# A change to a kernel

A Trainium2 kernel in Tile. Each change is traced through the code before it is run; then its result is given, and at the end why.

## The inputs

From the reference program:

~~~python
D_MODEL = 2048
BATCH = 1
SEQ = 256
DEPTH = 1
D_MIX = D_MODEL
HEAD_DIM = 128
N_Q_HEADS = 8
N_KV_HEADS = 2
GROUP = N_Q_HEADS // N_KV_HEADS
ATTN_W = N_Q_HEADS * HEAD_DIM
LRU_W = D_MIX - ATTN_W
LRU_BLOCKS = 8
LRU_BW = LRU_W // LRU_BLOCKS
LRU_C = 8.0
CONV_W = 4
CONV_LEFT = 2
D_FF = 5632
PLE_DIM = 256
GRID_W = 64
ROPE_THETA = 10000.0
AXIS_DIM = HEAD_DIM // 2
Q_BLOCK = 128
EPS = 1e-6
IN_COLS = ATTN_W + 2 * N_KV_HEADS * HEAD_DIM + 2 * LRU_W
kernel_name = "hymba_style_bidir_attn_rglru_macaron_layer"
_drawn_inputs = setup_inputs
def setup_inputs(seed: int = 0) -> dict:
    key = jax.random.key(seed)
    ks = jax.random.split(key, 32)
    f32 = jnp.float32
    def w(k, shape, fan_in, gain=1.0):
        return jax.random.normal(k, shape, f32) * (gain * fan_in ** -0.5)
    def gain(k, shape):
        return jnp.ones(shape, f32) + 0.01 * jax.random.normal(k, shape, f32)
    a0 = jax.random.uniform(ks[20], (DEPTH, 2, LRU_W), f32, 0.9, 0.999)
    sg = a0 ** (1.0 / LRU_C)
    lam = jnp.log(sg) - jnp.log1p(-sg)
    return {
        "x": jax.random.normal(ks[0], (BATCH, SEQ, D_MODEL), f32),
        "p": jax.random.normal(ks[1], (DEPTH, BATCH, SEQ, PLE_DIM), f32),
        "norm_ffn1": gain(ks[2], (DEPTH, D_MODEL)),
        "w1_ffn1": w(ks[3], (DEPTH, D_MODEL, D_FF), D_MODEL),
        "w3_ffn1": w(ks[4], (DEPTH, D_MODEL, D_FF), D_MODEL),
        "w2_ffn1": w(ks[5], (DEPTH, D_FF, D_MODEL), D_FF),
        "norm_mix": gain(ks[6], (DEPTH, D_MODEL)),
        "w_in": w(ks[7], (DEPTH, D_MODEL, IN_COLS), D_MODEL),
        "q_norm": gain(ks[8], (DEPTH, HEAD_DIM)),
        "k_norm": gain(ks[9], (DEPTH, HEAD_DIM)),
        "conv_w": w(ks[10], (DEPTH, CONV_W, LRU_W), CONV_W),
        "conv_b": 0.01 * jax.random.normal(ks[11], (DEPTH, LRU_W), f32),
        "lru_wa": w(ks[12], (DEPTH, 2, LRU_BLOCKS, LRU_BW, LRU_BW), LRU_BW),
        "lru_ba": 0.01 * jax.random.normal(ks[13], (DEPTH, 2, LRU_BLOCKS, LRU_BW), f32),
        "lru_wi": w(ks[14], (DEPTH, 2, LRU_BLOCKS, LRU_BW, LRU_BW), LRU_BW),
        "lru_bi": 0.01 * jax.random.normal(ks[15], (DEPTH, 2, LRU_BLOCKS, LRU_BW), f32),
        "lru_lambda": lam,
        "w_out": w(ks[16], (DEPTH, D_MIX, D_MODEL), D_MIX),
        "norm_ffn2": gain(ks[17], (DEPTH, D_MODEL)),
        "w1_ffn2": w(ks[18], (DEPTH, D_MODEL, D_FF), D_MODEL),
        "w3_ffn2": w(ks[19], (DEPTH, D_MODEL, D_FF), D_MODEL),
        "w2_ffn2": w(ks[21], (DEPTH, D_FF, D_MODEL), D_FF),
        "norm_ple": gain(ks[22], (DEPTH, D_MODEL)),
        "w_ple_gate": w(ks[23], (DEPTH, D_MODEL, D_MODEL), D_MODEL),
        "w_ple_proj": w(ks[24], (DEPTH, PLE_DIM, D_MODEL), PLE_DIM),
        "norm_final": gain(ks[25], (D_MODEL,)),
    }
def setup_inputs(seed=0):
    import zlib
    import numpy as np
    out = dict(_drawn_inputs(seed))
    spreads = {}
    factors = {'norm_ffn1': 8.0,
     'norm_mix': 8.0,
     'q_norm': 35.146,
     'k_norm': 35.557,
     'lru_ba': 64.0,
     'lru_bi': 49.407,
     'norm_ffn2': 200.0,
     'norm_ple': 200.0,
     'norm_final': 161.505,
     'p': 29.903,
     'conv_b': 8.0,
     'w_ple_gate': 46.456,
     'w_ple_proj': 29.737}
    for name, (base, spread) in spreads.items():
        noise = np.random.default_rng([zlib.crc32(name.encode()), seed]).standard_normal(out[name].shape)
        drawn = base * np.exp(spread * noise) if base else spread * noise
        out[name] = __import__('jax').numpy.asarray(drawn.astype(out[name].dtype))
    for name, factor in factors.items():
        out[name] = (out[name] * factor).astype(out[name].dtype)
    return out
~~~

## The kernel

This version passes the check below.

~~~python
import math
from contextlib import contextmanager
import numpy as np
import concourse.bass as bass
import concourse.tile as tile
from concourse import mybir
from concourse.masks import make_identity
from concourse._compat import with_exitstack
F32 = mybir.dt.float32
F32R = mybir.dt.float32r
AF = mybir.ActivationFunctionType
ALU = mybir.AluOpType
AX = mybir.AxisListType
PSUM = bass.MemoryType.PSUM
P = 128
D = 2048
S = 256
NH = S // P
FF = 5632
C = 512
NKD = D // P
NFC = FF // C
EPS = 1e-6
HD = 128
GRID_W = 64
THETA = 10000.0
O_G1, O_GM, O_G2, O_GP = 0, 16, 32, 48
O_BA, O_BI, O_LAM, O_CW, O_CB = 64, 80, 96, 112, 144
N_PAR = 152
@with_exitstack
def hymba_layer(ctx, tc, xT, x, pT, w1a, w3a, w2a, win, lruw, wout, w1b, w3b, w2b,
                wgate, wple, par, qkg, rope, gfin, out):
    nc = tc.nc
    const = ctx.enter_context(tc.tile_pool(name="const", bufs=1))
    wraw = ctx.enter_context(tc.tile_pool(name="wraw", bufs=3))
    wspl = ctx.enter_context(tc.tile_pool(name="wspl", bufs=4))
    act = ctx.enter_context(tc.tile_pool(name="act", bufs=4))
    mid = ctx.enter_context(tc.tile_pool(name="mid", bufs=19))
    tok = ctx.enter_context(tc.tile_pool(name="tok", bufs=7))
    sml = ctx.enter_context(tc.tile_pool(name="sml", bufs=4))
    acc = ctx.enter_context(tc.tile_pool(name="acc", bufs=5, space=PSUM))
    trp = ctx.enter_context(tc.tile_pool(name="trp", bufs=3, space=PSUM))
    def f32(ap):
        return ap.bitcast(F32)
    def flat(ap):
        return ap.rearrange("p a b -> p (a b)")
    def split(src, hi, lo):
        nc.scalar.copy(hi, src)
        nc.vector.tensor_tensor(lo, src, f32(hi), op=ALU.subtract)
    def split_gain(src, gain, hi, lo):
        nc.scalar.activation(hi, src, AF.Copy, scale=gain)
        nc.vector.scalar_tensor_tensor(lo, src, gain, f32(hi), op0=ALU.mult, op1=ALU.subtract)
    def wtiles(src, nk, step=4):
        step = min(step, nk)
        raw = wraw.tile([P, 4, C], F32, tag="raw", name="raw")
        for j in range(0, nk, step):
            nc.sync.dma_start(raw[:, j:j + step, :], src[:, j * C:(j + step) * C].rearrange(
                "p (k n) -> p k n", n=C))
        got = []
        for j in range(0, nk, 2):
            hi = wspl.tile([P, 2, C], F32R, tag="whi", name="whi")
            lo = wspl.tile([P, 2, C], F32R, tag="wlo", name="wlo")
            for i in range(0, 2, min(step, 2)):
                e = i + min(step, 2)
                split(raw[:, j + i:j + e, :], hi[:, i:e, :], lo[:, i:e, :])
            got += [(hi[:, 0, :], lo[:, 0, :]), (hi[:, 1, :], lo[:, 1, :])]
        return got
    @contextmanager
    def later(n):
        at = tc.cur_priority
        tc.cur_priority = at + n
        yield
        tc.cur_priority = at
    def mm3(ps, ah, al, wh, wl, first, last):
        nc.tensor.matmul(ps, lhsT=ah, rhs=wh, start=first, stop=False)
        nc.tensor.matmul(ps, lhsT=ah, rhs=wl, start=False, stop=False)
        nc.tensor.matmul(ps, lhsT=al, rhs=wh, start=False, stop=last)
    def proj(aT, srcs, nk=4, steps=(4, 4, 4, 4)):
        ps = [acc.tile([P, C], F32, tag="acc", name="acc") for _ in range(NH)]
        n = len(srcs)
        for g in range(n):
            if callable(aT[g]):
                aT[g] = aT[g]()
            hi, lo = aT[g]
            ws = wtiles(srcs[g], nk, steps[g % 4])
            for k in range(nk):
                for h in range(NH):
                    cols = slice(h * P, (h + 1) * P)
                    mm3(ps[h], hi[:, k, cols], lo[:, k, cols], *ws[k],
                        first=(g == 0 and k == 0), last=(g == n - 1 and k == nk - 1))
        return ps
    def act_pair(pool, tag):
        return (pool.tile([P, 4, S], F32R, tag=f"{tag}", name=f"{tag}_hi"),
                pool.tile([P, 4, S], F32R, tag=f"{tag}", name=f"{tag}_lo"))
    def act_pair2(tag):
        return (act.tile([P, 4, S], F32R, tag=f"{tag}_hi", name=f"{tag}_hi"),
                act.tile([P, 4, S], F32R, tag=f"{tag}_lo", name=f"{tag}_lo"))
    par_sb = const.tile([P, N_PAR], F32, name="par_sb")
    def first_act(g):
        def make():
            xr = mid.tile([P, 4, S], F32, tag="mid", name="xr")
            step = 2 if g == 0 else 4
            hi, lo = act_pair2("aT")
            for k in range(0, 4, step):
                nc.sync.dma_start(flat(xr[:, k:k + step, :]), xT[g, :, k * S:(k + step) * S])
                if g == 0 and k == 0:
                    nc.sync.dma_start(par_sb, par)
            for k in range(4):
                split_gain(xr[:, k, :], par_sb[:, O_G1 + 4 * g + k:O_G1 + 4 * g + k + 1],
                           hi[:, k, :], lo[:, k, :])
            return hi, lo
        return make
    a1 = [first_act(g) for g in range(4)]
    x_sb = const.tile([P, NH, D], F32, name="x_sb")
    ident = const.tile([P, P], F32, name="ident")
    make_identity(nc, ident)
    mhalf = const.tile([P, 8], F32, name="mhalf")
    nc.gpsimd.memset(mhalf, -0.5)
    def rsqrt(dst, ssum, n, width):
        v = sml.tile([P, 8], F32, tag="rs_v", name="rs_v")[:, :width]
        nc.vector.tensor_scalar(v, ssum, 1.0 / n, EPS, op0=ALU.mult, op1=ALU.add)
        nc.gpsimd.tensor_tensor(dst, v, mhalf[:, :width], op=ALU.pow)
    def square_sum(dst, src):
        junk = tok.tile([P, C], F32, tag="tok", name="junk")
        nc.scalar.activation(junk, src, AF.Square, accum_out=dst)
    def new_ssq():
        return sml.tile([P, NH, 4], F32, tag="ssq", name="ssq", bufs=2)
    def inv_rms(ssq):
        s = sml.tile([P, NH], F32, tag="ssum", name="ssum", bufs=2)
        nc.vector.reduce_sum(s, ssq, axis=AX.X)
        r = sml.tile([P, NH], F32, tag="inv", name="inv", bufs=2)
        rsqrt(r, s, D, NH)
        return r
    def transpose_into(blocks, evac):
        for b in range(2):
            ps = trp.tile([P, 2, S], F32, tag="tr", name="tr")
            for j in range(2):
                for h in range(NH):
                    nc.tensor.transpose(ps[:, j, h * P:(h + 1) * P],
                                        blocks[h][:, (2 * b + j) * P:(2 * b + j + 1) * P], ident)
            evac(b, ps)
    def residual(ps, n, scale):
        for h in range(NH):
            xs = x_sb[:, h, n * C:(n + 1) * C]
            nc.vector.scalar_tensor_tensor(xs, ps[h], scale, xs, op0=ALU.mult, op1=ALU.add)
    def next_act(n, gain_at, ssq):
        hi, lo = act_pair2("aT")
        def evac(b, ps):
            for j in range(2):
                k = 2 * b + j
                at = gain_at + 4 * n + k
                split_gain(ps[:, j, :], par_sb[:, at:at + 1], hi[:, k, :], lo[:, k, :])
        blocks = [x_sb[:, h, n * C:(n + 1) * C] for h in range(NH)]
        transpose_into(blocks, evac)
        for h in range(NH):
            square_sum(ssq[:, h, n:n + 1], blocks[h])
        return hi, lo
    def ffn(aT, norm, w1, w3, w2, gain_at, steps):
        r = None
        for part, (c0, c1) in enumerate(((0, 6), (6, NFC))):
            hT = []
            for c in range(c0, c1):
                pg = proj(aT, [w1[c, g] for g in range(4)], steps=steps if c == 0 else (4, 4, 4, 4))
                if r is None:
                    r = norm()
                sg = []
                for h in range(NH):
                    s = tok.tile([P, C], F32, tag="tok", name="sg")
                    nc.scalar.activation(s, pg[h], AF.Silu, scale=r[:, h:h + 1])
                    sg.append(s)
                pu = proj(aT, [w3[c, g] for g in range(4)])
                hs = []
                for h in range(NH):
                    t = tok.tile([P, C], F32, tag="tok", name="hs")
                    nc.vector.scalar_tensor_tensor(t, pu[h], r[:, h:h + 1], sg[h],
                                                   op0=ALU.mult, op1=ALU.mult)
                    hs.append(t)
                hi, lo = act_pair(mid, "mid")
                transpose_into(hs, lambda b, ps: split(
                    ps, hi[:, 2 * b:2 * b + 2, :], lo[:, 2 * b:2 * b + 2, :]))
                hT.append((hi, lo))
            done = part == 1
            nxt = []
            ssq = new_ssq() if done else None
            for n in range(4):
                ps = proj(hT, [w2[n, g] for g in range(c0, c1)])
                residual(ps, n, 0.5)
                if done:
                    nxt.append(next_act(n, gain_at, ssq))
        return nxt, inv_rms(ssq)
    def first_norm():
        for h in range(NH):
            nc.sync.dma_start(x_sb[:, h, :], x[h * P:(h + 1) * P, :])
        ssq = new_ssq()
        for h in range(NH):
            for n in range(4):
                square_sum(ssq[:, h, n:n + 1], x_sb[:, h, n * C:(n + 1) * C])
        return inv_rms(ssq)
    am, rm = ffn(a1, first_norm, w1a, w3a, w2a, O_GM, (1, 2, 4, 4))
    early = tc.cur_priority
    tc.cur_priority = early - 2000
    qkg_sb = tok.tile([P, C], F32, tag="tok", name="qkg_sb").rearrange("p (a d) -> p a d", d=HD)
    nc.sync.dma_start(qkg_sb, qkg.rearrange("p (a d) -> p a d", d=HD))
    rope_sb = tok.tile([P, C], F32, tag="tok", name="rope_sb")
    nc.sync.dma_start(rope_sb, rope)
    rope_sb = rope_sb.rearrange("p (a h d) -> p a h d", a=2, d=HD)
    tabs = const.tile([P, 2, 2, NH, HD], F32, name="tabs")
    for m in range(2):
        for t in range(2):
            for h in range(NH):
                nc.vector.tensor_mul(tabs[:, m, t, h, :], rope_sb[:, t, h, :], qkg_sb[:, 2 * m + t, :])
    cneg = const.tile([P, 16], F32, name="cneg")
    lam = par_sb[:, O_LAM:O_LAM + 16]
    t0 = sml.tile([P, 16], F32, tag="l0", name="l0", bufs=1)
    t1 = sml.tile([P, 16], F32, tag="l1", name="l1", bufs=1)
    t2 = sml.tile([P, 16], F32, tag="l2", name="l2", bufs=1)
    neg = sml.tile([P, 16], F32, tag="l3", name="l3", bufs=1)
    nc.vector.tensor_scalar(neg, lam, -1.0, None, op0=ALU.mult)
    nc.vector.tensor_tensor(t0, lam, neg, op=ALU.min)
    nc.scalar.activation(t0, t0, AF.Exp)
    nc.vector.tensor_scalar(t1, t0, 2.0, None, op0=ALU.add)
    nc.vector.reciprocal(t1, t1)
    nc.vector.tensor_mul(t0, t0, t1)
    nc.vector.tensor_mul(t1, t0, t0)
    nc.vector.tensor_scalar(t2, t1, 1.0 / 17, 1.0 / 15, op0=ALU.mult, op1=ALU.add)
    for k in (13, 11, 9, 7, 5, 3, 1):
        nc.vector.tensor_mul(t2, t2, t1)
        nc.vector.tensor_scalar(t2, t2, 1.0 / k, None, op0=ALU.add)
    nc.vector.tensor_mul(t2, t2, t0)
    nc.vector.tensor_scalar(neg, neg, 0.0, None, op0=ALU.max)
    nc.vector.scalar_tensor_tensor(t2, t2, 2.0, neg, op0=ALU.mult, op1=ALU.add)
    nc.vector.tensor_scalar(cneg, t2, -8.0, None, op0=ALU.mult)
    chalf = const.tile([P, 16], F32, name="chalf")
    nc.vector.tensor_scalar(chalf, t2, 4.0, None, op0=ALU.mult)
    tc.cur_priority = early
    def mtile(name):
        return mid.tile([P, 4, S], F32, tag="mid", name=name)
    uc, ucs = [], []
    for g in range(2):
        pu = proj(am, [win[3 + g, k] for k in range(4)])
        us = []
        for h in range(NH):
            t = tok.tile([P, C], F32, tag="tok", name="us")
            nc.scalar.activation(t, pu[h], AF.Copy, scale=rm[:, h:h + 1])
            us.append(t)
        u = mtile("uc")
        def conv(b, ps, u=u, g=g):
            for j in range(2):
                k = 2 * b + j
                blk = 4 * g + k
                def w(tap):
                    at = O_CW + 8 * tap + blk
                    return par_sb[:, at:at + 1]
                o, i = u[:, k, :], ps[:, j, :]
                nc.scalar.activation(o, i, AF.Identity, scale=w(2),
                                     bias=par_sb[:, O_CB + blk:O_CB + blk + 1])
                for tap, so, si in ((0, slice(2, S), slice(0, S - 2)),
                                    (1, slice(1, S), slice(0, S - 1)),
                                    (3, slice(0, S - 1), slice(1, S))):
                    nc.vector.scalar_tensor_tensor(o[:, so], i[:, si], w(tap), o[:, so],
                                                   op0=ALU.mult, op1=ALU.add)
        transpose_into(us, conv)
        hi, lo = act_pair(mid, "mid")
        split(u, hi, lo)
        uc.append(u)
        ucs.append((hi, lo))
    hsum = [None, None]
    def gates(d):
        raw = wraw.tile([P, 4, C], F32, tag="raw", name="raw")
        nc.sync.dma_start(raw, lruw[d].rearrange("p (k n) -> p k n", n=C))
        ws = []
        for m in range(2):
            hi = mid.tile([P, 2, C], F32R, tag="mid", name="gw_hi")
            lo = mid.tile([P, 2, C], F32R, tag="mid", name="gw_lo")
            split(raw[:, 2 * m:2 * m + 2, :], hi, lo)
            ws.append((hi, lo))
        made = []
        for g in range(2):
            hi, lo = ucs[g]
            for m in range(2):
                o = mtile("gate")
                wh, wl = ws[m][0][:, g, :], ws[m][1][:, g, :]
                for b in range(2):
                    ps = trp.tile([P, 2, S], F32, tag="tr", name="tr")
                    for j in range(2):
                        k = 2 * b + j
                        wc = slice(k * P, (k + 1) * P)
                        mm3(ps[:, j, :], wh[:, wc], wl[:, wc], hi[:, k, :], lo[:, k, :], True, True)
                    for j in range(2):
                        k = 2 * b + j
                        at = (O_BA, O_BI)[m] + 8 * d + 4 * g + k
                        nc.scalar.activation(o[:, k, :], ps[:, j, :], AF.Sigmoid,
                                             bias=par_sb[:, at:at + 1])
                made.append(o)
        for g in range(2):
            t, i = made[2 * g:2 * g + 2]
            a = mtile("a")
            for k in range(4):
                at = 8 * d + 4 * g + k
                nc.scalar.activation(a[:, k, :], t[:, k, :], AF.Exp, scale=cneg[:, at:at + 1])
                nc.scalar.activation(t[:, k, :], t[:, k, :], AF.Tanh, scale=chalf[:, at:at + 1])
            made.append(a)
        for g in range(2):
            t, i = made[2 * g:2 * g + 2]
            a = made[4 + g]
            nc.scalar.activation(flat(t), flat(t), AF.Sqrt)
            nc.gpsimd.tensor_tensor(flat(i), flat(i), flat(uc[g]), op=ALU.mult)
            nc.vector.scalar_tensor_tensor(flat(t), flat(a), 1.0, flat(t), op0=ALU.add, op1=ALU.mult)
            nc.vector.tensor_mul(flat(t), flat(t), flat(i))
            for k in range(4):
                rev = slice(None, None, -1) if d else slice(None)
                nc.vector.tensor_tensor_scan(i[:, k, rev], a[:, k, rev], t[:, k, rev], 0.0,
                                             op0=ALU.mult, op1=ALU.add)
            if d:
                nc.gpsimd.tensor_tensor(flat(i), flat(i), flat(hsum[g]), op=ALU.add)
            hsum[g] = i
    with later(100):
        gates(0)
    with later(220):
        gates(1)
    def head_rms(src, nh, half):
        ss = sml.tile([P, 4], F32, tag="qss", name="qss")[:, :nh]
        junk = tok.tile([P, C], F32, tag="tok", name="junk")
        for i in range(nh):
            nc.scalar.activation(junk[:, i * HD:(i + 1) * HD], src[:, i * HD:(i + 1) * HD],
                                 AF.Square, accum_out=ss[:, i:i + 1])
        rs = sml.tile([P, 4], F32, tag="qrs", name="qrs")[:, :nh]
        rsqrt(rs, ss, HD, nh)
        return rs
    def rotate(src, nh, half, m):
        sv = src.rearrange("p (h d) -> p h d", d=HD)
        w = nh * HD
        sq = tok.tile([P, C], F32, tag="tok", name="sq")[:, :w].rearrange("p (h d) -> p h d", d=HD)
        cb = tabs[:, m, 0, half, :].unsqueeze(1).broadcast_to([P, nh, HD])
        sb = tabs[:, m, 1, half, :].unsqueeze(1).broadcast_to([P, nh, HD])
        for e in range(2):
            nc.vector.tensor_tensor(sq[:, :, e::2], sv[:, :, 1 - e::2], sb[:, :, e::2], op=ALU.mult)
        nc.vector.tensor_tensor(sv, sv, cb, op=ALU.mult)
        nc.vector.tensor_tensor(sv, sv, sq, op=ALU.add)
        return src
    kv = []
    pkv = proj(am, [win[2, k] for k in range(4)])
    kro = []
    for h in range(NH):
        t = tok.tile([P, C], F32, tag="kv", name="kv", bufs=2)
        nc.scalar.activation(t, pkv[h], AF.Copy, scale=rm[:, h:h + 1])
        kv.append(t)
        rs = head_rms(t[:, 0:2 * HD], 2, h)
        for j in range(2):
            nc.vector.tensor_scalar(t[:, j * HD:(j + 1) * HD], t[:, j * HD:(j + 1) * HD],
                                    rs[:, j:j + 1], None, op0=ALU.mult)
        kro.append(rotate(t[:, 0:2 * HD], 2, h, 1))
    kT = mtile("kT")[:, 0:2, :]
    ps = trp.tile([P, 2, S], F32, tag="tr", name="tr")
    for j in range(2):
        for h in range(NH):
            nc.tensor.transpose(ps[:, j, h * P:(h + 1) * P], kro[h][:, j * P:(j + 1) * P], ident)
    nc.scalar.copy(kT, ps)
    scale = 1.0 / math.sqrt(HD)
    mixT = []
    for qc in range(2):
        pq = proj(am, [win[qc, k] for k in range(4)])
        qro, qsc = [], []
        for h in range(NH):
            t = tok.tile([P, C], F32, tag="tok", name="qs")
            nc.scalar.activation(t, pq[h], AF.Copy, scale=rm[:, h:h + 1])
            rs = head_rms(t, 4, h)
            qs = sml.tile([P, 4], F32, tag="qsc", name="qsc")
            nc.vector.tensor_scalar(qs, rs, scale, None, op0=ALU.mult)
            qsc.append(qs)
            qro.append(rotate(t, 4, h, 0))
        qT = mtile("qT")
        transpose_into(qro, lambda b, ps: nc.scalar.copy(qT[:, 2 * b:2 * b + 2, :], ps))
        hi, lo = act_pair(mid, "mid")
        for hp in range(2):
            pn = []
            for h in range(NH):
                ps = trp.tile([P, 2, S], F32, tag="tr", name="tr")
                for j in range(2):
                    nc.tensor.matmul(ps[:, j, :], lhsT=qT[:, 2 * hp + j, h * P:(h + 1) * P],
                                     rhs=kT[:, qc, :], start=True, stop=True)
                st = sml.tile([P, 4, 2], F32, tag="st", name="st")
                nc.vector.reduce_max(st[:, 0, :], ps, axis=AX.X)
                hq = qsc[h][:, 2 * hp:2 * hp + 2]
                nc.vector.scalar_tensor_tensor(st[:, 1, :], st[:, 0, :], -1.0, hq,
                                               op0=ALU.mult, op1=ALU.mult)
                pt = tok.tile([P, C], F32, tag="tok", name="pt").rearrange("p (j s) -> p j s", s=S)
                for j in range(2):
                    nc.scalar.activation(pt[:, j, :], ps[:, j, :], AF.Exp, scale=hq[:, j:j + 1],
                                         bias=st[:, 1, j:j + 1], accum_out=st[:, 2, j:j + 1])
                nc.vector.reciprocal(st[:, 3, :], st[:, 2, :])
                for j in range(2):
                    nc.vector.tensor_scalar(pt[:, j, :], pt[:, j, :], st[:, 3, j:j + 1], None,
                                            op0=ALU.mult)
                pn.append(pt)
            po = trp.tile([P, 2, S], F32, tag="tr", name="po")
            for j in range(2):
                ps = trp.tile([P, 2, S], F32, tag="tr", name="tr")
                for sb in range(2):
                    for h in range(NH):
                        nc.tensor.transpose(ps[:, sb, h * P:(h + 1) * P],
                                            pn[h][:, j, sb * P:(sb + 1) * P], ident)
                pT_sb = tok.tile([P, C], F32, tag="tok", name="pT_sb").rearrange("p (j s) -> p j s", s=S)
                nc.scalar.copy(pT_sb, ps)
                for sb in range(2):
                    nc.tensor.matmul(po[:, j, :], lhsT=kv[sb][:, (2 + qc) * HD:(3 + qc) * HD],
                                     rhs=pT_sb[:, sb, :], start=sb == 0, stop=sb == 1)
            split(po, hi[:, 2 * hp:2 * hp + 2, :], lo[:, 2 * hp:2 * hp + 2, :])
        mixT.append((hi, lo))
    for g in range(2):
        py = proj(am, [win[5 + g, k] for k in range(4)])
        ys = []
        for h in range(NH):
            t = tok.tile([P, C], F32, tag="tok", name="ys")
            nc.scalar.activation(t, py[h], AF.Gelu_apprx_tanh, scale=rm[:, h:h + 1])
            ys.append(t)
        hi, lo = act_pair(mid, "mid")
        hs = hsum[g]
        def times(b, ps, hs=hs, hi=hi, lo=lo):
            part = hs[:, 2 * b:2 * b + 2, :]
            nc.vector.tensor_tensor(part, ps, part, op=ALU.mult)
            split(part, hi[:, 2 * b:2 * b + 2, :], lo[:, 2 * b:2 * b + 2, :])
        transpose_into(ys, times)
        mixT.append((hi, lo))
    a2, ssq2 = [], new_ssq()
    for n in range(4):
        ps = proj(mixT, [wout[n, g] for g in range(4)])
        residual(ps, n, 1.0)
        a2.append(next_act(n, O_G2, ssq2))
    r2 = inv_rms(ssq2)
    ap, rp = ffn(a2, lambda: r2, w1b, w3b, w2b, O_GP, (4, 4, 4, 4))
    pr = wraw.tile([P, 4, C], F32, tag="raw", name="raw")
    nc.sync.dma_start(pr[:, 0, :], pT)
    pp = mid.tile([P, 4, S], F32R, tag="mid", name="pp")
    split(pr[:, 0, :].rearrange("p (k t) -> p k t", t=S), pp[:, 0:2, :], pp[:, 2:4, :])
    gf = []
    for n in range(2):
        t = mtile("gf")
        nc.sync.dma_start(flat(t), gfin[n * 1024:(n + 1) * 1024].partition_broadcast(P))
        gf += [flat(t[:, 0:2, :]), flat(t[:, 2:4, :])]
    ssq3 = new_ssq()
    def embed(n):
        pe = []
        for ps in proj([(pp[:, 0:2, :], pp[:, 2:4, :])], [wple[n]], nk=2):
            t = tok.tile([P, C], F32, tag="tok", name="pe")
            nc.scalar.copy(t, ps)
            pe.append(t)
        return pe
    def gated(n, h, ps, pe):
        xs = x_sb[:, h, n * C:(n + 1) * C]
        s = tok.tile([P, C], F32, tag="tok", name="gs")
        nc.scalar.activation(s, ps, AF.Sigmoid, scale=rp[:, h:h + 1])
        nc.vector.tensor_mul(s, s, pe)
        nc.vector.tensor_add(xs, xs, s)
        square_sum(ssq3[:, h, n:n + 1], xs)
        return xs
    for n in range(3):
        pe = embed(n)
        pg = proj(ap, [wgate[n, g] for g in range(4)])
        for h in range(NH):
            xs = gated(n, h, pg[h], pe[h])
            nc.vector.tensor_mul(xs, xs, gf[n])
    pe = embed(3)
    held = []
    for g in range(4):
        raw = wraw.tile([P, 4, C], F32, tag="raw", name="raw")
        nc.sync.dma_start(raw, wgate[3, g].rearrange("p (k n) -> p k n", n=C))
        for j in range(0, 4, 2):
            hi = mid.tile([P, 2, C], F32R, tag="mid", name="wh_hi")
            lo = mid.tile([P, 2, C], F32R, tag="mid", name="wh_lo")
            split(raw[:, j:j + 2, :], hi, lo)
            held += [(hi[:, 0, :], lo[:, 0, :]), (hi[:, 1, :], lo[:, 1, :])]
    for h in range(NH):
        ps = acc.tile([P, C], F32, tag="acc", name="acc")
        for k in range(NKD):
            hi, lo = ap[k // 4]
            cols = slice(h * P, (h + 1) * P)
            mm3(ps, hi[:, k % 4, cols], lo[:, k % 4, cols], *held[k], first=k == 0, last=k == NKD - 1)
        xs = gated(3, h, ps, pe[h])
        ss = sml.tile([P, 1], F32, tag="fss", name="fss")
        nc.vector.reduce_sum(ss, ssq3[:, h, :], axis=AX.X)
        rf = sml.tile([P, 1], F32, tag="frs", name="frs")
        rsqrt(rf, ss, D, 1)
        for n in (3, 0, 1, 2):
            xs = x_sb[:, h, n * C:(n + 1) * C]
            if n == 3:
                nc.vector.scalar_tensor_tensor(xs, xs, rf, gf[3], op0=ALU.mult, op1=ALU.mult)
            elif n == 2:
                nc.vector.tensor_scalar(xs, xs, rf, None, op0=ALU.mult)
            else:
                nc.scalar.activation(xs, xs, AF.Copy, scale=rf)
            nc.sync.dma_start(out[h * P:(h + 1) * P, n * C:(n + 1) * C], xs)
def _tiles(w, kg=4):
    k, n = w.shape
    t = w.reshape(k // (kg * P), kg, P, n // C, C).transpose(3, 0, 2, 1, 4)
    return np.ascontiguousarray(t).reshape(n // C, k // (kg * P), P, kg * C)
def _cols(v):
    return np.ascontiguousarray(v.reshape(-1, P).T)
def _rope_tables():
    f = np.float32
    rows = S // GRID_W
    r = np.repeat(np.arange(rows, dtype=f), GRID_W)
    c = np.tile(np.arange(GRID_W, dtype=f), rows)
    ax = HD // 2
    inv = np.power(f(THETA), -np.arange(0, ax, 2, dtype=f) / f(ax)).astype(f)
    ang = np.concatenate([r[:, None] * inv, c[:, None] * inv], axis=-1).astype(f)
    cos, sin = np.cos(ang), np.sin(ang)
    cf = np.repeat(cos, 2, axis=-1)
    sf = np.stack([-sin, sin], axis=-1).reshape(S, HD)
    both = np.stack([cf, sf]).reshape(2, NH, P, HD).transpose(2, 0, 1, 3)
    return np.ascontiguousarray(both.reshape(P, 2 * NH * HD).astype(f))
def kernel(x, p, norm_ffn1, w1_ffn1, w3_ffn1, w2_ffn1, norm_mix, w_in, q_norm, k_norm,
           conv_w, conv_b, lru_wa, lru_ba, lru_wi, lru_bi, lru_lambda, w_out,
           norm_ffn2, w1_ffn2, w3_ffn2, w2_ffn2, norm_ple, w_ple_gate, w_ple_proj, norm_final):
    import concourse.bacc as bacc
    from concourse.bass_utils import run_bass_kernel_spmd
    A = np.asarray
    x0 = A(x)[0]
    lru = np.stack([A(lru_wa)[0], A(lru_wi)[0]]).reshape(2, 2, 2, 4, P, P)
    lru = np.ascontiguousarray(lru.transpose(1, 4, 0, 2, 3, 5)).reshape(2, P, 4 * C)
    par = np.concatenate([_cols(A(v)[0]) for v in (norm_ffn1, norm_mix, norm_ffn2, norm_ple, lru_ba,
                                                   lru_bi, lru_lambda, conv_w, conv_b)], axis=1)
    def swapped(v):
        return v.reshape(-1, 2)[:, ::-1].reshape(-1)
    qn, kn = A(q_norm)[0], A(k_norm)[0]
    qkg = np.concatenate([qn, swapped(qn), kn, swapped(kn)])
    arrays = {
        "xT": np.ascontiguousarray(x0.T.reshape(4, 4, P, S).transpose(0, 2, 1, 3)).reshape(4, P, 4 * S),
        "x": x0,
        "pT": np.ascontiguousarray(A(p)[0, 0].T.reshape(2, P, S).transpose(1, 0, 2)).reshape(P, 2 * S),
        "w1a": _tiles(A(w1_ffn1)[0]), "w3a": _tiles(A(w3_ffn1)[0]), "w2a": _tiles(A(w2_ffn1)[0]),
        "win": _tiles(A(w_in)[0]),
        "lruw": lru,
        "wout": _tiles(A(w_out)[0]),
        "w1b": _tiles(A(w1_ffn2)[0]), "w3b": _tiles(A(w3_ffn2)[0]), "w2b": _tiles(A(w2_ffn2)[0]),
        "wgate": _tiles(A(w_ple_gate)[0]),
        "wple": _tiles(A(w_ple_proj)[0], 2)[:, 0],
        "par": par,
        "qkg": np.broadcast_to(qkg, (P, 4 * HD)),
        "rope": _rope_tables(),
        "gfin": A(norm_final),
    }
    nc = bacc.Bacc("TRN2", target_bir_lowering=False, num_devices=1)
    sent, args = {}, []
    for name, a in arrays.items():
        a = np.ascontiguousarray(a)
        sent[f"in_{name}"] = a
        args.append(nc.dram_tensor(f"in_{name}", a.shape, mybir.dt.from_np(a.dtype), kind="ExternalInput").ap())
    args.append(nc.dram_tensor("out_0", (S, D), F32, kind="ExternalOutput").ap())
    with tile.TileContext(nc, schedule_with_timeline_sim=True) as tc:
        hymba_layer(tc, *args)
    r = run_bass_kernel_spmd(nc, [sent], core_ids=[0])
    return r.results[0]["out_0"].reshape(1, S, D)
~~~

## The check

Each version is built for the chip and then run in the instruction-level simulator with its race detector on. The run must end, and the outputs must be finite and agree with the reference within bounds. A version can fail by a data race, a semaphore race, a deadlock, NaN or inf, wrong values, a read of memory that it has not written, or a refusal by the build. The simulator fills memory that was never written with NaN and refuses most reads of bytes that still belong to an earlier tile. Tile gives a tile its slot at its first write; tiles of one tag take their slots in the order in which the code first writes them, while other ready work may be reordered; a deadlock over slots is found when the kernel is built.

## Change 1, to the kernel above

~~~diff
--- before.py
+++ after.py
@@ -27,6 +27,7 @@
 O_G1, O_GM, O_G2, O_GP = 0, 16, 32, 48
 O_BA, O_BI, O_LAM, O_CW, O_CB = 64, 80, 96, 112, 144
 N_PAR = 152
+LATER = 0
 @with_exitstack
 def hymba_layer(ctx, tc, xT, x, pT, w1a, w3a, w2a, win, lruw, wout, w1b, w3b, w2b,
                 wgate, wple, par, qkg, rope, gfin, out):
@@ -50,11 +51,12 @@
     def split_gain(src, gain, hi, lo):
         nc.scalar.activation(hi, src, AF.Copy, scale=gain)
         nc.vector.scalar_tensor_tensor(lo, src, gain, f32(hi), op0=ALU.mult, op1=ALU.subtract)
+    newest = [None]
     def wtiles(src, nk, step=4):
         step = min(step, nk)
         raw = wraw.tile([P, 4, C], F32, tag="raw", name="raw")
         for j in range(0, nk, step):
-            nc.sync.dma_start(raw[:, j:j + step, :], src[:, j * C:(j + step) * C].rearrange(
+            newest[0] = nc.sync.dma_start(raw[:, j:j + step, :], src[:, j * C:(j + step) * C].rearrange(
                 "p (k n) -> p k n", n=C))
         got = []
         for j in range(0, nk, 2):
@@ -230,21 +232,12 @@
     nc.vector.tensor_scalar(neg, neg, 0.0, None, op0=ALU.max)
     nc.vector.scalar_tensor_tensor(t2, t2, 2.0, neg, op0=ALU.mult, op1=ALU.add)
     nc.vector.tensor_scalar(cneg, t2, -8.0, None, op0=ALU.mult)
-    chalf = const.tile([P, 16], F32, name="chalf")
-    nc.vector.tensor_scalar(chalf, t2, 4.0, None, op0=ALU.mult)
     tc.cur_priority = early
     def mtile(name):
         return mid.tile([P, 4, S], F32, tag="mid", name=name)
-    uc, ucs = [], []
-    for g in range(2):
-        pu = proj(am, [win[3 + g, k] for k in range(4)])
-        us = []
-        for h in range(NH):
-            t = tok.tile([P, C], F32, tag="tok", name="us")
-            nc.scalar.activation(t, pu[h], AF.Copy, scale=rm[:, h:h + 1])
-            us.append(t)
+    def conv(us):
         u = mtile("uc")
-        def conv(b, ps, u=u, g=g):
+        def taps(b, ps):
             for j in range(2):
                 k = 2 * b + j
                 blk = 4 * g + k
@@ -259,65 +252,69 @@
                                     (3, slice(0, S - 1), slice(1, S))):
                     nc.vector.scalar_tensor_tensor(o[:, so], i[:, si], w(tap), o[:, so],
                                                    op0=ALU.mult, op1=ALU.add)
-        transpose_into(us, conv)
+        transpose_into(us, taps)
         hi, lo = act_pair(mid, "mid")
         split(u, hi, lo)
-        uc.append(u)
-        ucs.append((hi, lo))
-    hsum = [None, None]
-    def gates(d):
+        return u, hi, lo
+    def scans(g, u, hi, lo):
         raw = wraw.tile([P, 4, C], F32, tag="raw", name="raw")
-        nc.sync.dma_start(raw, lruw[d].rearrange("p (k n) -> p k n", n=C))
-        ws = []
-        for m in range(2):
-            hi = mid.tile([P, 2, C], F32R, tag="mid", name="gw_hi")
-            lo = mid.tile([P, 2, C], F32R, tag="mid", name="gw_lo")
-            split(raw[:, 2 * m:2 * m + 2, :], hi, lo)
-            ws.append((hi, lo))
-        made = []
-        for g in range(2):
-            hi, lo = ucs[g]
+        load = nc.sync.dma_start(raw, lruw[g].rearrange("p (k n) -> p k n", n=C))
+        tc.add_manual_dep(load.ins, newest[0].ins.name, mybir.DependencyInfo(
+            mybir.DependencyClass.NoSync, mybir.DependencyReason.DATA), reason="loads in order")
+        r, i = [], []
+        for d in range(2):
+            wh = mid.tile([P, 2, C], F32R, tag="mid", name="gw_hi")
+            wl = mid.tile([P, 2, C], F32R, tag="mid", name="gw_lo")
+            split(raw[:, 2 * d:2 * d + 2, :], wh, wl)
             for m in range(2):
                 o = mtile("gate")
-                wh, wl = ws[m][0][:, g, :], ws[m][1][:, g, :]
                 for b in range(2):
                     ps = trp.tile([P, 2, S], F32, tag="tr", name="tr")
                     for j in range(2):
                         k = 2 * b + j
                         wc = slice(k * P, (k + 1) * P)
-                        mm3(ps[:, j, :], wh[:, wc], wl[:, wc], hi[:, k, :], lo[:, k, :], True, True)
+                        mm3(ps[:, j, :], wh[:, m, wc], wl[:, m, wc], hi[:, k, :], lo[:, k, :],
+                            True, True)
                     for j in range(2):
                         k = 2 * b + j
                         at = (O_BA, O_BI)[m] + 8 * d + 4 * g + k
                         nc.scalar.activation(o[:, k, :], ps[:, j, :], AF.Sigmoid,
                                              bias=par_sb[:, at:at + 1])
-                made.append(o)
-        for g in range(2):
-            t, i = made[2 * g:2 * g + 2]
-            a = mtile("a")
-            for k in range(4):
-                at = 8 * d + 4 * g + k
-                nc.scalar.activation(a[:, k, :], t[:, k, :], AF.Exp, scale=cneg[:, at:at + 1])
-                nc.scalar.activation(t[:, k, :], t[:, k, :], AF.Tanh, scale=chalf[:, at:at + 1])
-            made.append(a)
-        for g in range(2):
-            t, i = made[2 * g:2 * g + 2]
-            a = made[4 + g]
-            nc.scalar.activation(flat(t), flat(t), AF.Sqrt)
-            nc.gpsimd.tensor_tensor(flat(i), flat(i), flat(uc[g]), op=ALU.mult)
-            nc.vector.scalar_tensor_tensor(flat(t), flat(a), 1.0, flat(t), op0=ALU.add, op1=ALU.mult)
-            nc.vector.tensor_mul(flat(t), flat(t), flat(i))
+                (r, i)[m].append(o)
+        a = []
+        for d in range(2):
+            t = mtile("a")
+            cb = cneg[:, 8 * d + 4 * g:8 * d + 4 * g + 4].unsqueeze(2).broadcast_to([P, 4, S])
+            nc.gpsimd.tensor_tensor(r[d], r[d], cb, op=ALU.mult)
+            nc.scalar.activation(flat(t), flat(r[d]), AF.Exp)
+            nc.scalar.activation(flat(r[d]), flat(r[d]), AF.Tanh, scale=-0.5)
+            a.append(t)
+        for d in range(2):
+            nc.scalar.activation(flat(r[d]), flat(r[d]), AF.Sqrt)
+            nc.gpsimd.tensor_tensor(flat(i[d]), flat(i[d]), flat(u), op=ALU.mult)
+            nc.vector.scalar_tensor_tensor(flat(r[d]), flat(a[d]), 1.0, flat(r[d]),
+                                           op0=ALU.add, op1=ALU.mult)
+            nc.vector.tensor_mul(flat(r[d]), flat(r[d]), flat(i[d]))
             for k in range(4):
                 rev = slice(None, None, -1) if d else slice(None)
-                nc.vector.tensor_tensor_scan(i[:, k, rev], a[:, k, rev], t[:, k, rev], 0.0,
+                nc.vector.tensor_tensor_scan(i[d][:, k, rev], a[d][:, k, rev], r[d][:, k, rev], 0.0,
                                              op0=ALU.mult, op1=ALU.add)
-            if d:
-                nc.gpsimd.tensor_tensor(flat(i), flat(i), flat(hsum[g]), op=ALU.add)
-            hsum[g] = i
-    with later(100):
-        gates(0)
-    with later(220):
-        gates(1)
+        nc.gpsimd.tensor_tensor(flat(i[0]), flat(i[0]), flat(i[1]), op=ALU.add)
+        return i[0]
+    def token_major(ps, func):
+        got = []
+        for h in range(NH):
+            t = tok.tile([P, C], F32, tag="tok", name="us")
+            nc.scalar.activation(t, ps[h], func, scale=rm[:, h:h + 1])
+            got.append(t)
+        return got
+    ucs, hsum = [], []
+    for g in range(2):
+        us = token_major(proj(am, [win[3 + g, k] for k in range(4)]), AF.Copy)
+        if g:
+            with later(LATER):
+                hsum.append(scans(0, *ucs[0]))
+        ucs.append(conv(us))
     def head_rms(src, nh, half):
         ss = sml.tile([P, 4], F32, tag="qss", name="qss")[:, :nh]
         junk = tok.tile([P, C], F32, tag="tok", name="junk")
@@ -356,6 +353,8 @@
         for h in range(NH):
             nc.tensor.transpose(ps[:, j, h * P:(h + 1) * P], kro[h][:, j * P:(j + 1) * P], ident)
     nc.scalar.copy(kT, ps)
+    with later(LATER):
+        hsum.append(scans(1, *ucs[1]))
     scale = 1.0 / math.sqrt(HD)
     mixT = []
     for qc in range(2):
@@ -408,12 +407,7 @@
             split(po, hi[:, 2 * hp:2 * hp + 2, :], lo[:, 2 * hp:2 * hp + 2, :])
         mixT.append((hi, lo))
     for g in range(2):
-        py = proj(am, [win[5 + g, k] for k in range(4)])
-        ys = []
-        for h in range(NH):
-            t = tok.tile([P, C], F32, tag="tok", name="ys")
-            nc.scalar.activation(t, py[h], AF.Gelu_apprx_tanh, scale=rm[:, h:h + 1])
-            ys.append(t)
+        ys = token_major(proj(am, [win[5 + g, k] for k in range(4)]), AF.Gelu_apprx_tanh)
         hi, lo = act_pair(mid, "mid")
         hs = hsum[g]
         def times(b, ps, hs=hs, hi=hi, lo=lo):
@@ -517,7 +511,7 @@
     A = np.asarray
     x0 = A(x)[0]
     lru = np.stack([A(lru_wa)[0], A(lru_wi)[0]]).reshape(2, 2, 2, 4, P, P)
-    lru = np.ascontiguousarray(lru.transpose(1, 4, 0, 2, 3, 5)).reshape(2, P, 4 * C)
+    lru = np.ascontiguousarray(lru.transpose(2, 4, 1, 0, 3, 5)).reshape(2, P, 4 * C)
     par = np.concatenate([_cols(A(v)[0]) for v in (norm_ffn1, norm_mix, norm_ffn2, norm_ple, lru_ba,
                                                    lru_bi, lru_lambda, conv_w, conv_b)], axis=1)
     def swapped(v):
~~~

### Trace

1. Hunks in order.
 - New module constant `LATER = 0`.
 - `newest = [None]`; `wtiles` stores its latest `nc.sync.dma_start` there.
 - `chalf` goes, and with it its write.
 - The projection loop and `conv` become `conv(us)` with inner `taps`; tags "mid", "tr".
 - `gates(d)` becomes `scans(g, u, hi, lo)`: one `raw` per channel group, a manual dependency, weights `wh`/`wl`, lists `r`, `i`, `a`, a GpSimd multiply by a broadcast of `cneg`, Exp, Tanh, Sqrt, scans, a sum; tags "raw", "mid", "tr".
 - `token_major` is factored out; `scans(0)` runs between the second projection and its `conv`.
 - `scans(1)` follows `nc.scalar.copy(kT, ps)`.
 - The Gelu part uses `token_major`.
 - The host layout of `lruw` changes to `transpose(2, 4, 1, 0, 3, 5)`.

2. Host layout against device slices. The stack, reshaped, has axes (m, d, g, k, in, out). The new transpose gives (g, in, d, m, k, out), flattened to (2, P, 2048). Chunks of 512 along the row are numbered 2d+m, and inside a chunk block k takes columns 128k to 128k+127. The code loads `lruw[g]`, splits `raw[:, 2 * d:2 * d + 2, :]`, and reads `wh[:, m, wc]`. For d=0, m=0: chunk 0. For d=1, m=0: chunk 2. For d=1, m=1, k=3: chunk 3, columns 384 to 511. Each is the matrix of that direction, gate and block. The old row was 2m+g for fixed d, and both sides moved together.

3. Biases and lambda columns. `at = (O_BA, O_BI)[m] + 8 * d + 4 * g + k`: for d=1, g=1, k=3, m=1 it is 80+15=95, the last `lru_bi` column. `cneg[:, 8 * d + 4 * g:8 * d + 4 * g + 4]` covers columns 12 to 15 for d=g=1, inside 16. `.unsqueeze(2).broadcast_to([P, 4, S])` gives one value per partition and block, repeated over 256 tokens, in the `[P, 4, S]` shape of `r[d]`.

4. Does the formula survive the loss of `chalf`? Let s be the softplus in `t2` and y = 8·s·sigmoid. Before: a = exp(cneg·sig) = exp(−y), and Tanh with scale 4s gave tanh(y/2). Now `r[d]` is overwritten with −y; Exp gives exp(−y); Tanh with `scale=-0.5` gives tanh(y/2), which is not negative. Sqrt then times (a+1) is sqrt((1−a)/(1+a))·(1+a) = sqrt(1−a²). A sigmoid rounded to 0 gives −0 and then 0, so no NaN arises. The values agree up to rounding.

5. In-place order inside `scans`. Exp reads `flat(r[d])` into `t`, and Tanh then overwrites `r[d]`; Tile tracks that write after read. The GpSimd product rewrites `i[d]`; the vector multiply reads it into `r[d]`; only then does the scan write `i[d]`. For d=1 all three scan operands take `rev`, so the reversed order is consistent. The last line adds `i[1]` into `i[0]`, both already scanned. All new GpSimd operands are SBUF tiles ("mid" and const), and the Trainium skill forbids that engine only PSUM. Multiply and multiply with a stride-0 operand work on the same partitions as their producers, so the cross-core hazard between Pool instructions does not arise.

6. Closures. `taps` reads `g`, which is no default argument now. Is it stale? `g` is the loop variable of `for g in range(2)` in the layer function; `transpose_into(us, taps)` calls it at once, so it is 0 and then 1. `scans` has its own `g` parameter and cannot alter the outer one. `scans(0, ...)` therefore leaves the outer value at 1 for the following `conv(us)`. `hi, lo` and `u` are returned in the order that `*ucs[0]` unpacks.

7. First writes. `ucs[0]` is appended in trip 0, before `scans(0, *ucs[0])` in trip 1. `ucs[1]` exists before `scans(1, ...)`. `hsum` has two entries in order 0, 1 before `hs = hsum[g]`. Each gate tile gets all four `o[:, k, :]` from the Sigmoids before any reader; `raw` is filled whole by one DMA. Nothing still mentions `chalf`.

8. PSUM banks. Each `ps` is `[P, 2, S]`, 2 KiB, one bank. For j=0 the three matmuls of `mm3` finish their group, then j=1 starts with `start=True`, clearing only the bits, per the Trainium skill's PSUM page; the j=0 sums stay, and nothing adds to them again. Sigmoids follow under Tile's bank tracking.

9. Slots of "mid", 19, in code order. Trip 0: uc0, hi, lo make 3. `scans(0)`: two weights and two gates per direction make 11, two `a` tiles make 13. Afterwards only hsum0 is needed later. `conv` of trip 1 adds 3 (4 live), kT makes 5, `scans(1)` adds 10 to reach 15. Then hsum0, hsum1 and kT stay while attention adds qT and a pair per trip; the Gelu pairs bring mixT to 8 plus hsum. Always below 19, and each release depends only on code written earlier.

10. Other tags and the priority reset. `later(0)` puts the counter back, so `scans` shares priorities with what follows. Could a later tile take a slot out of turn? First writes of one tag keep code order. In trip 1 the two "us" tiles stay in tok (2 of 7) while `scans(0)`, which uses no tok, runs; its "tr" tiles need only Sigmoids into free gate slots. "raw" has 3 slots, and the `scans` tile depends on its splits alone. In code order every wait is met.

11. The manual dependency. `tc.add_manual_dep(load.ins, newest[0].ins.name, ...)`: if the edge ran the other way, an earlier load would wait on a later one, and the raw slot order would oppose it. The name `reason="loads in order"` and the parallel form of `issue_after`, whose edge goes from the new instruction to the earlier one, fix the direction: `load` follows `newest`. For g=0 that is the last load of `win[4, 3]`, for g=1 of `win[2, 3]`; both are earlier on the same sync queue, so no semaphore is needed, and data waits come from the tiles themselves.

12. Space: `chalf` frees 64 bytes, and no pool grows.

13. Forecast: no fault was found. The riskiest new access is `wh[:, m, wc]` in the rearranged weights, closed by the `transpose(2, 4, 1, 0, 3, 5)` line; next is the manual edge, closed by both loads sitting on one queue in code order. The version should pass.

Verdict before the run: it passes the check (chance of passing: 91 in 100).

### Result

The version passed the check.

## Why change 1 passed

A near version deadlocked:

~~~text
DeadlockException: Deadlock detected!
  line 544, in kernel: with tile.TileContext(nc, schedule_with_timeline_sim=True) as tc:
~~~

From that version to this one:

~~~diff
--- before.py
+++ after.py
@@ -260,5 +260,5 @@
         raw = wraw.tile([P, 4, C], F32, tag="raw", name="raw")
         load = nc.sync.dma_start(raw, lruw[g].rearrange("p (k n) -> p k n", n=C))
-        tc.add_manual_dep(newest[0].ins, load.ins.name, mybir.DependencyInfo(
+        tc.add_manual_dep(load.ins, newest[0].ins.name, mybir.DependencyInfo(
             mybir.DependencyClass.NoSync, mybir.DependencyReason.DATA), reason="loads in order")
         r, i = [], []
~~~

The easiest place to break was the ordering edge inside `scans`. The passing line `tc.add_manual_dep(load.ins, newest[0].ins.name, ...)` makes `load`, the fetch of `lruw[g]`, depend on `newest[0]`, the last projection-weight load written before it: `win[4, 3]` for g=0, `win[2, 3]` for g=1. Both are on `nc.sync`, and their tiles share tag "raw", so the edge points the way the code already goes.

The near version differs only in swapping the two instructions, and the build stopped with `DeadlockException: Deadlock detected!`. There the earlier load had to follow `load`. The single DMA of that projection tile is its first write (`step` is 4), and the check states that tiles of one tag are first written in code order, so `load` had to follow it too. That closes a cycle; the message names no pair, so this pair is likely.

The deciding rule is that stated tag order together with the argument direction: the first instruction waits for the named one. The two runs support that direction. The rest of the rewrite holds because the host transpose `(2, 4, 1, 0, 3, 5)` and the reads `wh[:, m, wc]` moved together, and in the rewritten stretch at most 15 of the 19 "mid" slots are live.

On a chip. No chip run of this version is shown, and a pass in the simulator leaves that open.

The trace in hindsight. The forecast was right. Step 11 decided it: it asked about the reversed edge, named the opposing "raw" slot order, and identified `win[4, 3]` and `win[2, 3]` as the earlier loads. Its direction was inferred from `reason="loads in order"` and the resemblance to `issue_after`; the pair of runs now supports it. Recounted: chunk 2d+m in step 2, bias column 80+8+4+3=95 in step 3, the tanh argument −0.5·(−y)=y/2 in step 4, and 5+4+4+2=15 slots in step 9 all agree. The pass settles slots, values and the closure over `g` for this build and the simulator.

To carry over. When a change adds a manual dependency between two loads whose tiles share a pool tag, check which argument is the waiter and that the edge agrees with the order in which the code first writes those tiles.
